# A change to a kernel

A Trainium2 kernel in raw Bass. Each change is traced through the code before it is run; then its result is given, and at the end why.

## The inputs

From the reference program:

~~~python
D_MODEL = 2048
BATCH = 1
SEQ = 256
DEPTH = 1
DEC_BATCH = 8
DEC_SEQ = 4
PAST_LEN = 2048
PAGE_SIZE = 128
HG_HEADS = 16
HG_DK = 128
HG_DV = 128
HG_CHUNK = 32
GDN_QK_HEADS = 16
GDN_V_HEADS = 32
GDN_DK = 128
GDN_DV = 128
GDN_CHUNK = 64
CONV_W = 4
D_FF = 4 * D_MODEL
NORM_EPS = 1e-6
HG_W = HG_HEADS * HG_DK
HG_VW = HG_HEADS * HG_DV
GDN_QK_W = GDN_QK_HEADS * GDN_DK
GDN_V_W = GDN_V_HEADS * GDN_DV
CONV_CH = 2 * GDN_QK_W + GDN_V_W
GDN_SCALE = GDN_DK ** -0.5
IN_SPLITS = (HG_W, HG_W, HG_VW, HG_VW, GDN_QK_W, GDN_QK_W, GDN_V_W, GDN_V_W, GDN_V_HEADS, GDN_V_HEADS, D_MODEL, D_MODEL)
N_IN = 4 * HG_W + 2 * GDN_QK_W + 2 * GDN_V_W + 2 * GDN_V_HEADS + 2 * D_MODEL
kernel_name = "hybrid_hgrn2_gdn_decoder_step"
_drawn_inputs = setup_inputs
def setup_inputs(seed: int = 0) -> dict:
    key = jax.random.key(seed)
    ks = jax.random.split(key, 24)
    f32 = jnp.float32
    def nrm(k, shape, scale):
        return jax.random.normal(k, shape, f32) * scale
    dt = jnp.exp(jax.random.uniform(ks[14], (DEPTH, GDN_V_HEADS), f32, math.log(1e-3), math.log(1e-1)))
    return {
        "x_prompt": nrm(ks[0], (BATCH, SEQ, D_MODEL), 1.0),
        "x_sample": nrm(ks[1], (DEC_BATCH, DEC_SEQ, D_MODEL), 1.0),
        "state_hgrn": nrm(ks[2], (DEPTH, DEC_BATCH, HG_HEADS, HG_DK, HG_DV), 0.5),
        "state_gdn": nrm(ks[3], (DEPTH, DEC_BATCH, GDN_V_HEADS, GDN_DK, GDN_DV), 0.1),
        "cache_conv": nrm(ks[4], (DEPTH, DEC_BATCH, CONV_W - 1, CONV_CH), 1.0),
        "c_prompt": nrm(ks[5], (BATCH, D_MODEL), 1.0),
        "c_sample": nrm(ks[6], (DEC_BATCH, D_MODEL), 1.0),
        "lb_logits": nrm(ks[7], (DEPTH + 1, HG_W), 0.1),
        "w_ada": nrm(ks[8], (DEPTH, D_MODEL, 6 * D_MODEL), 0.5 * D_MODEL ** -0.5),
        "b_ada": nrm(ks[9], (DEPTH, 6 * D_MODEL), 0.02),
        "norm_g": 1.0 + nrm(ks[10], (DEPTH, 4, D_MODEL), 0.02),
        "w_in": nrm(ks[11], (DEPTH, D_MODEL, N_IN), D_MODEL ** -0.5),
        "conv_w": nrm(ks[12], (DEPTH, CONV_W, CONV_CH), CONV_W ** -0.5),
        "A_log": jnp.log(jax.random.uniform(ks[13], (DEPTH, GDN_V_HEADS), f32, 1.0, 16.0)),
        "dt_bias": dt + jnp.log(-jnp.expm1(-dt)),
        "hg_norm_g": 1.0 + nrm(ks[15], (DEPTH, HG_DV), 0.02),
        "gdn_norm_g": 1.0 + nrm(ks[16], (DEPTH, GDN_DV), 0.02),
        "w_out_hg": nrm(ks[17], (DEPTH, HG_VW, D_MODEL), HG_VW ** -0.5),
        "w_out_gdn": nrm(ks[18], (DEPTH, GDN_V_W, D_MODEL), GDN_V_W ** -0.5),
        "w_o": nrm(ks[19], (DEPTH, D_MODEL, D_MODEL), D_MODEL ** -0.5),
        "w_up": nrm(ks[20], (DEPTH, D_MODEL, D_FF), D_MODEL ** -0.5),
        "w_down": nrm(ks[21], (DEPTH, D_FF, D_MODEL), D_FF ** -0.5),
    }
def setup_inputs(seed=0):
    import zlib
    import numpy as np
    out = dict(_drawn_inputs(seed))
    spreads = {}
    factors = {}
    for name, (base, spread) in spreads.items():
        noise = np.random.default_rng([zlib.crc32(name.encode()), seed]).standard_normal(out[name].shape)
        drawn = base * np.exp(spread * noise) if base else spread * noise
        out[name] = jnp.asarray(drawn.astype(out[name].dtype))
    for name, factor in factors.items():
        out[name] = (out[name] * factor).astype(out[name].dtype)
    return out
~~~

## The kernel

This version passes the check below. Parts that the changes do not touch are left out, as marked.

~~~python
from contextlib import ExitStack
import concourse.bass as bass
from concourse import mybir
F32 = mybir.dt.float32
F32R = mybir.dt.float32r
ALU = mybir.AluOpType
ACT = mybir.ActivationFunctionType
TABLE_SET = "natural_log_exp_and_others"
P = 128
RAW = 8
SPLIT = 4
PK = 4
AHEAD = 3
EPS = 1e-6
SIGNALS = (
# ... lines 16 to 26 left out
    "g_qw g_sw g_qws g_vtt g_vns g_vx g_dss g_s0 g_sdec g_snew g_o g_osq g_oss g_ossln "
    "g_ors g_ohi g_olo g_zexp g_z g_stored g_stored_s "
    "t_den t_out t_stored0 t_stored1 t_in0 t_in1 t_s2 t_s3 m_hi m_lo w_sum w_ss w_ln w_rs w_h w_hsq "
    "w_xin w_clear w_t2 w_xturned b_lo b_hi y_turned y_out"
).split()
COUNTS_ON = {
    "lb_exp": "x_rs", "beta_exp": "x_rs", "soft_ln": "x_rs", "soft_den": "lb_diff", "bg_made": "lb_diff",
    "g_d": "h_turned", "g_kk": "h_ds", "g_y": "h_ss", "g_uts": "h_o", "g_qn": "h_qexp", "g_nln": "h_ln",
    "g_nrs": "h_gexp", "g_nsq": "h_tok", "g_nss": "h_qden", "g_sf": "h_qrec", "g_qpt": "h_sq", "g_ex": "h_ssln", "g_wcp": "h_rs", "g_ocp": "h_e",
    "g_cden": "h_gden", "g_crec": "h_grec", "g_zden": "h_fden",
# ... lines 37 to 45 stand in the diff
MIXED_BEFORE = (0, 2, 4, 6, 10, 12, 14, 16, 16)
MIXED_PIECES = 4 * MIXED_SLABS + 16
PRO_PIECES = (2, 3, 5, 6, 8, 9, 11, 12)
# ... lines 49 to 81 left out
def hybrid_layer(nc, x_prompt, x_sample, state_hgrn, state_gdn, cache_conv, c_prompt, c_sample, lb_logits,
# ... lines 83 to 85 left out
    TP, D = x_prompt.shape[1:]
    NB, TS = x_sample.shape[:2]
    NS = NB * TS
    T = TP + NS
    KT = D // P
    HH = state_hgrn.shape[2]
    GH = state_gdn.shape[2]
    GJ = GH // 2
    HC, GC = 32, 64
# ... lines 95 to 139 left out
        before = sum(16 * MIXED_BLOCKS for stage in MIXED if stage + KT <= slab)
        return At(slab, n, slabs, before, mixed)
    ADA_LOADS = 16 * ADA_BLOCKS
    with ExitStack() as ctx:
        def scoped(stack):
            def sb(name, shape, dt=F32):
                return stack.enter_context(nc.sbuf_tensor(name, shape, dt))
            return sb
        sb = scoped(ctx)
        sg = {n: ctx.enter_context(nc.semaphore(n)) for n in SIGNALS}
# ... lines 150 to 173 left out
        ident = sb("ident", [P, P])
        ones = sb("ones", [P, P])
        smask = sb("smask", [NS, NS])
        cm4 = sb("cm4", [P, NB])
# ... lines 178 to 180 left out
        m_str_s = sb("m_str_s", [NS, NS])
# ... lines 182 to 185 left out
        tab = sb("tab", [P, GH, 34])
        with ExitStack() as front:
            sb = scoped(front)
            hmask = sb("hmask", [P, P])
# ... lines 190 to 195 stand in the diff
            bgT = sb("bgT", [P, 3, 2 * GH])
            gx = sb("gx", [P, 2, 2, GH])
            gxs = sb("gxs", [NS, NB, GH])
            bgs = sb("bgs", [P, 576])
            bge = sb("bge", [P, 3, GH])
# ... lines 201 to 236 left out
        with ExitStack() as part:
# ... lines 238 to 241 left out
            gC = sb("g_C", [P, 4, T])
            gz = sb("g_z", [P, 2, T])
            gcc = sb("g_cc", [P, 4, P])
            gtail = sb("g_tail", [P, 4, 27])
            gtk = sb("g_tk", [P, 3, P])
# ... lines 247 to 253 stand in the diff
            gqpT = sb("g_qpT", [P, 2, TP])
            gGR = sb("g_GR", [P, 2, 2, 2, P])
# ... lines 256 to 267 left out
            gPU = sb("g_PU", [P, 4, P])
            gPUs = sb("g_PUs", [NS, 2, NS])
# ... lines 270 to 280 stand in the diff
            gn1 = sb("g_n1", [P, 2, T])
            gn2 = sb("g_n2", [P, 2, T])
            gsc = sb("g_sc", [P, 2, 25])
# ... lines 284 to 302 left out
        R = {b: ctx.enter_context(nc.psum_tensor(f"bank{b}", [P, 512], F32)) for b in range(2, 8)}
# ... lines 304 to 462 left out
        def _(pe):
            mm, turn = nc.tensor.matmul, nc.tensor.transpose
# ... lines 465 to 553 left out
            def bg_steps(s):
                if s == 10:
                    pe.wait_ge(sg["bg_made"], 3)
                    for a in range(3):
                        rows_ = P if a < 2 else NS
                        last = turn(R[4][0:rows_, 64 * a:64 * a + 64], bg[:, 0, a * P:a * P + rows_], ident[0:64, 0:64])
                    last.then_inc(sg["bg_turned"], 1)
                if s == 14:
                    pe.wait_ge(sg["bg_taken"], 1)
                    pe.wait_ge(sg["consts_made"], 2)
# ... lines 564 to 570 stand in the diff
            def hgrn_steps(s, n):
                if s == 0:
                    pe.wait_ge(sg["h_decayed"], n + 1)
                    pe.wait_ge(sg["h_decayed_p"], n + 1)
                    pe.wait_ge(sg["h_new"], 8 * n)
                    pe.wait_ge(sg["h_rs"], n)
                    for a in range(2):
                        turn(R[2][:, a * P:(a + 1) * P], hX[:, 3, a * P:(a + 1) * P], ident[:, :])
                        turn(R[2][:, (2 + a) * P:(3 + a) * P], hi_[:, a * P:(a + 1) * P], ident[:, :])
                    turn(R[3][:, 0:P], hk4[:, :, :].rearrange("p g t -> p (g t)"), ident[:, :])
# ... lines 581 to 584 left out
                if s == 8:
                    pe.wait_ge(sg["h_tok"], n + 1)
                    pe.wait_ge(sg["h_spread"], n + 1)
                    pe.wait_ge(sg["h_step"], 8 * n)
# ... lines 589 to 606 left out
                if s in (15, 16):
                    first, end = ((1, 5), (5, NHC))[s - 15]
                    pe.wait_ge(sg["h_step"], 8 * n + end - 1)
# ... lines 610 to 635 left out
            pe.wait_ge(sg["h_ohi"], HH)
# ... lines 637 to 639 left out
            def delta_first(s, j):
# ... lines 641 to 646 left out
                if s in (16, 24):
                    k = (s - 16) // 8
                    pe.wait_ge(sg["g_nsq"], EARLIER + 2 * j + k + 1)
                    pe.wait_ge(sg["g_qn"], EARLIER + 2 * j + k)
                    pe.wait_ge(sg["g_halo"], j + 1)
                    pe.wait_ge(sg["g_vt"], EARLIER + j)
                    mm(R[7][:, 0:T], ones[:, :], gns[:, 0, :], start=True, stop=True).then_inc(sg["g_nss"], 1)
                if s == 30:
                    pe.wait_ge(sg["g_qn"], EARLIER + 2 * j + 2)
# ... lines 656 to 658 left out
                    mm(R[4][0:NS, 0:2 * NS], gC[:, 1, TP:T], gC[:, 0:2, TP:T], start=True, stop=True).then_inc(sg["g_kk"], 1)
                if s == 31:
# ... lines 661 to 668 left out
                    mm(R[4][0:NS, 448:512], m_str_s[:, :], gGRs[:, 1].rearrange("p e s -> p (e s)"), start=True,
                       stop=True).then_inc(sg["g_d"], 1)
                if s == 42:
                    pe.wait_ge(sg["g_c"], 4 * (j + 1))
                    pe.wait_ge(sg["g_qn"], EARLIER + 2 * j + 2)
# ... lines 674 to 676 left out
                    pe.wait_ge(sg["g_st"], 4 * j)
                    for k in range(4):
# ... lines 679 to 685 stand in the diff
                    for k in range(4):
                        last = turn(R[7][0:27, k * P:(k + 1) * P], gtail[:, k, :], ident[:, :])
                    last.then_inc(sg["g_tail_turned"], 1)
            def delta_second(s, n, halos):
                if s == 1:
                    pe.wait_ge(sg["g_qp"], n + 1)
                    pe.wait_ge(sg["g_tokv"], EARLIER + n + 1)
# ... lines 693 to 711 left out
                if s in UT:
                    l = UT.index(s) + 1
# ... lines 714 to 719 stand in the diff
                        last = mm(R[2][:, p * P:(p + 1) * P], gT[:, p, :], gPU[:, p, :], start=True, stop=True)
                    if l == 1:
# ... lines 722 to 724 left out
                if s == 8:
                    pe.wait_ge(sg["g_unew"], 5 * n + 1)
                    pe.wait_ge(sg["g_tokd"], EARLIER + n + 1)
# ... lines 728 to 733 left out
                if s in (9, 10, 11, 12):
                    if s == 9:
                        pe.wait_ge(sg["g_qw"], n + 1)
                        pe.wait_ge(sg["g_s0"], 32 * (n + 1))
                    for i in range(*((0, 5), (5, 8), (8, 11), (11, 2 * NB))[s - 9]):
                        e, b = i // NB, i % NB
                        last = mm(R[4][:, 64 * e + 8 * b:64 * e + 8 * b + 8], gS0[:, e, b, :],
                                  gQW[:, e, b].rearrange("p k t -> p (k t)"), start=True, stop=True)
                    if s == 12:
                        last.then_inc(sg["g_sw"], 1)
# ... lines 744 to 750 stand in the diff
                    pe.wait_ge(sg["g_vx"], 2 * n + e + 1)
                    pe.wait_ge(sg["g_qws"], n + 1)
# ... lines 753 to 759 stand in the diff
                    pe.wait_ge(sg["g_unew"], 5 * n + 5)
                    pe.wait_ge(sg["g_tnew"], 4 * n + 4)
# ... lines 762 to 767 left out
                    last.then_inc(sg["g_w"], 1)
                if s in DS:
# ... lines 770 to 773 left out
                    a, col = c // 2, 2 * P * (c % 2)
# ... lines 775 to 778 left out
                if s in WS:
# ... lines 780 to 783 left out
                    rows_ = slice(0, GC if c == 2 else P)
# ... lines 785 to 789 left out
                if s == 37:
# ... lines 791 to 793 left out
                    pe.wait_ge(sg["g_vt"], EARLIER + n + 1)
# ... lines 795 to 887 left out
        def _(act):
# ... lines 889 to 914 left out
            for c in range(ADA_BLOCKS):
                for l in range(8):
# ... lines 917 to 926 left out
                    if (c, l) == (1, 4):
                        act.wait_ge(sg["pro_act"], 3)
                        f(xss[:, 1, :], xss[:, 0, :], ACT.Ln, scale=1.0 / D, bias=eps[:, :]).then_inc(sg["pro_act"], 1)
                        act.wait_ge(sg["pro_act"], 4)
                        f(xss[:, 2, :], xss[:, 1, :], ACT.Exp, scale=-0.5).then_inc(sg["x_rs"], 1)
                        act.wait_ge(sg["lb_diff"], 1)
                        f(lbx[:, 2:4, :], lbx[:, 0:2, :], ACT.Exp).then_inc(sg["lb_exp"], 1)
                    if c > 2 and c % 2 == 1 and l in (0, 2, 4, 6):
                        a_out(4 * (c // 2 - 1) + l // 2)
            def split_hi(at, k):
# ... lines 937 to 940 left out
                f(whi[:, s], raw[:, r], ACT.Copy).then_inc(sg["hi_made"], 1)
            def slab_done(at, k):
                act.wait_ge(sg["piece_used"], at.slab_end(k))
            def mod_out(at, k, q):
                if at.mixed and (k, q) == (MIXED_SLABS - 1, 2):
                    act.wait_ge(sg["piece_used"], at.pieces_before(at.piece(k, q)))
                    f(mod_rows[at.slab0][:, 0:AW], R[4][0:2 * NC, :], ACT.Copy).then_inc(sg["ada_rows"], 1)
# ... lines 948 to 964 left out
            def bg_steps(s):
                if s == 1:
                    slab_done(pos(S_BG), 0)
                    f(bg[0:GH, 1, :], acc[0][0:GH, 0:T], ACT.Exp, scale=-1.0).then_inc(sg["beta_exp"], 1)
                if s == 3:
                    act.wait_ge(sg["acc_free0"], 1)
                    f(bg[GH:2 * GH, 2, :], bg[GH:2 * GH, 1, :], ACT.Abs).then_inc(sg["soft_exp"], 1)
                    act.wait_ge(sg["soft_exp"], 1)
                    f(bg[GH:2 * GH, 3, :], bg[GH:2 * GH, 2, :], ACT.Exp, scale=-1.0)
                    f(bgc[GH:2 * GH, 2:3], bgc[GH:2 * GH, 1:2], ACT.Exp).then_inc(sg["soft_exp"], 1)
                if s == 5:
                    act.wait_ge(sg["soft_den"], 2)
                    f(bg[GH:2 * GH, 2, :], bg[GH:2 * GH, 4, :], ACT.Ln).then_inc(sg["soft_ln"], 1)
# ... lines 978 to 984 stand in the diff
                    f(bgs[:, 192:576], R[3][:, 0:384], ACT.Exp).then_inc(sg["chunk_exp"], 1)
            def sigmoid(buf, out, exp_done, log_done, result):
# ... lines 987 to 989 left out
                f(out, buf, ACT.Exp, scale=-1.0).then_inc(result, 1)
            def hgrn_own(at, s, i):
                if s == 8:
                    slab_done(at, 0)
                    act.wait_ge(sg[f"acc_free{at.bank(1)}"], at.drained(1))
                    f(he[:, :], acc[at.bank(0)][:, 0:T], ACT.Exp, scale=-1.0).then_inc(sg["h_qexp"], 1)
                    sigmoid(he[:, :], he[:, :], (sg["h_qexp"], i + 1), (sg["h_qden"], i + 1), sg["h_qrec"])
                if s == 16:
                    slab_done(at, 1)
                    act.wait_ge(sg[f"acc_free{at.bank(0)}"], at.drained(0) + 1)
                    f(he[:, :], acc[at.bank(1)][:, 0:T], ACT.Exp,
                      scale=-1.0).then_inc(sg[f"acc_free{at.bank(1)}"], 1)
# ... lines 1002 to 1006 left out
                if s == 22:
                    act.wait_ge(sg["h_diff"], i + 1)
                    act.wait_ge(sg["h_new"], 8 * i)
# ... lines 1010 to 1014 left out
                    f(hE[:, 3, :], hD[:, 1, :], ACT.Exp).then_inc(sg["h_e"], 1)
                if s == 24:
# ... lines 1017 to 1019 left out
                    f(hi_[:, :], acc[at.bank(2)][:, 0:T], ACT.Copy).then_inc(sg[f"acc_free{at.bank(2)}"], 1)
                if s == 32:
                    slab_done(at, 3)
                    act.wait_ge(sg["h_f"], i + 1)
                    f(he[:, :], acc[at.bank(3)][:, 0:T], ACT.Exp, scale=-1.0).then_inc(sg["h_gexp"], 1)
                    sigmoid(he[:, :], he[:, :], (sg["h_gexp"], i + 1), (sg["h_gden"], i + 1), sg["h_grec"])
            def hgrn_prev(s, n):
                if s == 1:
# ... lines 1028 to 1031 left out
                    f(hst[:, :, :], R[3][:, 0:2 * P].rearrange("p (k d) -> p k d", d=P), ACT.Copy).then_inc(sg["h_tok"], 1)
# ... lines 1033 to 1036 left out
                if s == 20:
                    act.wait_ge(sg["h_ss"], n + 1)
                    act.wait_ge(sg["h_t1"], n)
                    f(hse[:, :], R[4][:, 0:T], ACT.Ln, scale=1.0 / P, bias=eps[:, :]).then_inc(sg["h_ssln"], 1)
                    act.wait_ge(sg["h_ssln"], n + 1)
                    f(hrs[:, :], hse[:, :], ACT.Exp, scale=-0.5).then_inc(sg["h_rs"], 1)
                if s == 23:
                    act.wait_ge(sg["h_out"], n + 1)
                    f(ohi[:, n, :] if isinstance(n, int) else ohi[:, bass.ds(n, 1), :].squeeze(1), hof[:, :], ACT.Copy).then_inc(sg["h_ohi"], 1)
# ... lines 1046 to 1056 left out
            def gate(at, k, g, pairs):
                slab_done(at, k)
                act.wait_ge(sg["t_out"], atleast0(g - 1))
                f(pa[:, k % 2, :], acc[at.bank(k)][:, 0:T], ACT.Exp,
                  scale=-1.0).then_inc(sg[f"acc_free{at.bank(k)}"], 1)
# ... lines 1062 to 1081 left out
            def delta_own(at, s, j):
                if s == 5:
                    act.wait_ge(sg["g_tap"], 4 * j)
                    for k, (first, mul, size) in enumerate(((0, 1, 1), (GJ, 1, 1), (2 * GJ, 2, 2))):
                        src = taps[:, :, first + j * mul:first + j * mul + size] if isinstance(j, int) else \
                            taps[:, :, bass.ds(first + j * mul, size)]
# ... lines 1088 to 1093 stand in the diff
                    f(gGRs[:, :].rearrange("p k e s -> p (k e s)"), R[4][0:NS, 384:512], ACT.Exp).then_inc(sg["g_ex"], 1)
                if s in (8, 16, 24, 32):
# ... lines 1096 to 1099 left out
                    f(gU[:, k, 3:3 + TP], src[:, 0:TP], ACT.Copy)
                    f(sample_of(gU[:, k, :], TS)[:, :, 3:], src[:, TP:T].rearrange("p (b t) -> p b t", t=TS),
                      ACT.Copy).then_inc(sg[f"acc_free{at.bank(k)}"], 1)
                if s in (12, 20, 28, 36):
# ... lines 1104 to 1107 left out
                    f(gce[:, 0:CW], gca[:, 0:CW], ACT.Exp, scale=-1.0).then_inc(sg["g_cexp"], 1)
                    m = 4 * j + k + 1
                    sigmoid(gce[:, 0:CW], gce[:, 0:CW], (sg["g_cexp"], m), (sg["g_cden"], EARLIER + m), sg["g_crec"])
                if s in (14, 22):
# ... lines 1112 to 1114 left out
                    f(gns[:, 0, :], gC[:, k, :], ACT.Square).then_inc(sg["g_nsq"], 1)
                if s in (17, 25):
# ... lines 1117 to 1120 left out
                    f(R[7][:, 0:T], gns[:, 1, :], ACT.Exp, scale=-0.5).then_inc(sg["g_nrs"], 1)
                if s == 43:
                    act.wait_ge(sg["g_tail_turned"], j + 1)
                    act.wait_ge(sg["g_tail_stored"], 96 * j)
                    f(gto[:, :, :], R[7][0:27, :].rearrange("p (k d) -> p k d", d=P), ACT.Copy).then_inc(sg["g_tail_out"], 1)
                if s == 45:
# ... lines 1127 to 1130 left out
                    for a in range(3):
                        m = P if a < 2 else NS
                        for e in range(2):
                            last = f(gqp[0:m, a, e, :], R[3][0:m, a * P:(a + 1) * P], ACT.Copy, scale=gsc[0:m, e, a:a + 1])
                    last.then_inc(sg["g_qp"], 1)
                if s in (42, 48):
                    k = (s - 42) // 6
                    slab_done(at, 4 + k)
                    act.wait_ge(sg["g_c"], 4 * j + 4)
                    act.wait_ge(sg["g_z"], 2 * j + k)
# ... lines 1141 to 1146 stand in the diff
            def delta_prev(s, n, slot):
                if s == 1:
                    act.wait_ge(sg["g_qk_turned"], n + 1)
                    for e in range(2):
                        bank = (R[6], R[5])[e]
                        f(gqpT[:, e, :], bank[:, 0:TP], ACT.Copy)
                        last = f(gQW[:, e, :, 0, :], bank[:, TP:T].rearrange("p (b t) -> p b t", t=TS), ACT.Copy)
# ... lines 1154 to 1156 left out
                if s in PU:
# ... lines 1158 to 1160 left out
                    if l == 1:
                        last = f(gPUs[:, :, :], R[5][0:NS, 0:2 * NS].rearrange("p (e s) -> p e s", s=NS), ACT.Copy)
                    last.then_inc(sg["g_pucp"], 1)
                if s == 8:
                    act.wait_ge(sg["g_uts"], EARLIER + n + 1)
                    f(gQW[:, :, :, 1, :], R[7][:, 0:2 * NS].rearrange("p (e b t) -> p e b t", e=2, t=TS), ACT.Copy,
                      scale=-1.0).then_inc(sg["g_qw"], 1)
                if s == 12:
                    act.wait_ge(sg["g_sw"], n + 1)
                    act.wait_ge(sg["g_oadd"], EARLIER + n)
# ... lines 1171 to 1176 stand in the diff
                    f(gPU[:, :, :], R[3][:, :].rearrange("p (q s) -> p q s", s=P), ACT.Copy, scale=-1.0).then_inc(sg["g_wcp"], 1)
                if s in VN:
# ... lines 1179 to 1181 left out
                    f(gvn[r0:r0 + GC, a], (R[2], R[6])[a][r0:r0 + GC, 0:2 * P].rearrange("p (e v) -> p e v", v=P),
                      ACT.Copy).then_inc(sg["g_vn"], 1)
# ... lines 1184 to 1191 left out
                if s == 40:
                    act.wait_ge(sg["g_oss"], n + 1)
                    act.wait_ge(sg["g_olo"], n)
                    for e in range(2):
                        f(gn2[:, e, :], (R[7], R[4])[e][:, 0:T], ACT.Ln, scale=1.0 / P, bias=eps[:, :]).then_inc(sg["g_ossln"], 1)
                    act.wait_ge(sg["g_ossln"], 2 * n + 2)
                    f(gn1[:, :, :], gn2[:, :, :], ACT.Exp, scale=-0.5).then_inc(sg["g_ors"], 1)
                if s == 43:
                    act.wait_ge(sg["g_out"], EARLIER + n + 1)
                    f(ohi[:, bass.ds(2 * slot, 2), :] if not isinstance(slot, int) else ohi[:, 2 * slot:2 * slot + 2, :],
                      gn2[:, :, :], ACT.Copy).then_inc(sg["g_ohi"], 1)
# ... lines 1203 to 1212 left out
            def first_half(at, n):
                for k in range(MIXED_SLABS):
# ... lines 1215 to 1217 left out
                    f(pb[:, k % 2, :], acc[at.bank(k)][:, 0:T], ACT.Copy).then_inc(sg[f"acc_free{at.bank(k)}"], 1)
# ... lines 1219 to 1235 left out
            def mixed(at, n):
                for k in range(MIXED_SLABS):
# ... lines 1238 to 1242 left out
                    f(block_of(mix, 2 * n, k)[:, 0:TP], acc[at.bank(k)][:, 0:TP], ACT.Copy,
                      scale=mod_of(2, MIXED_SLABS * n + k)[:, 0:1])
# ... lines 1245 to 1293 left out
            with act.Fori(0, KT // 2) as n:
                at = ff_pos(FG - 1, n + KT // 2)
                for k in range(2):
# ... lines 1297 to 1300 left out
                    f(block_of(wsq, n, k)[:, 0:TP], block_of(mix, n, k)[:, 0:TP], ACT.Copy,
                      scale=mod_of(5, 2 * n + k)[:, 0:1]).then_inc(sg["w_hs"], 1)
# ... lines 1303 to 1310 left out
        def _(dve):
            ts, tt_, stt, rec = nc.vector.tensor_scalar, nc.vector.tensor_tensor, nc.vector.scalar_tensor_tensor, nc.vector.reciprocal
            copy, flip = nc.vector.tensor_copy, nc.vector.transpose
            MUL, ADD, SUB = ALU.mult, ALU.add, ALU.subtract
# ... lines 1315 to 1366 left out
            for c in range(ADA_BLOCKS):
                for l in range(8):
# ... lines 1369 to 1373 left out
                    if (c, l) in ((0, 1), (0, 3)):
                        rows_ = slice(NS, 2 * NS) if l == 1 else slice(2 * NS, P)
# ... lines 1376 to 1446 left out
            def bg_steps(s):
                if s == 2:
# ... lines 1449 to 1451 left out
                    ts(bg[hi2, 1, :], acc[0][hi2, 0:T], bgc[hi2, 0:1], None, ADD).then_inc(sg["acc_free0"], 1)
                    step(ts(bg[lo_, 2, :], bg[lo_, 1, :], 1.0, None, ADD))
                    step(rec(bg[lo_, 0, :], bg[lo_, 2, :]))
                if s == 4:
                    dve.wait_ge(sg["soft_exp"], 2)
                    ts(bg[hi2, 4, :], bg[hi2, 3, :], 1.0, None, ADD).then_inc(sg["soft_den"], 1)
                if s == 6:
# ... lines 1459 to 1461 left out
                    step(tt_(bg[hi2, 4, :], bg[hi2, 3, :], bg[hi2, 2, :], ADD))
                    ts(bg[hi2, 0, :], bg[hi2, 4, :], bgc[hi2, 2:3], -1.0, MUL, MUL).then_inc(sg["bg_made"], 1)
                if s == 11:
                    dve.wait_ge(sg["bg_turned"], 1)
                    step(copy(bgT[:, 0:2, :], R[4][:, 0:128].rearrange("p (a h) -> p a h", h=2 * GH)))
                    step(copy(bgT[0:NS, 2, :], R[4][0:NS, 128:192]))
                    for a in range(2):
                        for c in range(2):
# ... lines 1470 to 1475 stand in the diff
                    dve.wait_ge(sg["chunk_exp"], 1)
                    m = P if a < 2 else NS
                    sums = bgs[:, 0:128].rearrange("p (k a h) -> p k a h", k=2, a=2)[:, :, a] if a < 2 else \
                        bgs[0:NS, 128:192].rearrange("p (k h) -> p k h", k=2)
                    copy(tab[0:m, :, a], bgT[0:m, a, 0:GH])
# ... lines 1481 to 1487 stand in the diff
                if s == 31:
                    copy(tab[:, :, 18:30], bgs[:, 192:576].rearrange("p (c h) -> p h c", h=GH)).then_inc(sg["tab_made"], 1)
            def at_chunk(ap, which):
                p_, s_ = ap[:, 0:TP].rearrange("p (c t) -> p c t", t=HC), ap[:, TP:T].rearrange("p (b t) -> p b t", t=TS)
                kp, ks = (HC // 2, TS // 2) if which == "middle" else (HC - 1, TS - 1)
                return (p_[:, :, kp:kp + 1].to_broadcast([P, NHC, HC]), s_[:, :, ks:ks + 1].to_broadcast([P, NB, TS]))
            def by_chunk(ap):
                return ap[:, 0:TP].rearrange("p (c t) -> p c t", t=HC), ap[:, TP:T].rearrange("p (b t) -> p b t", t=TS)
# ... lines 1496 to 1498 left out
            def hgrn_own(at, s, i):
                if s == 9:
                    dve.wait_ge(sg["h_decayed_p"], i)
                    silu(at, 0, i, "q", hq[:, :])
                    copy(hsc[:, :], lbt[:, i, :] if isinstance(i, int) else lbt[:, bass.ds(i, 1), :].squeeze(1)).then_inc(sg["h_sc"], 1)
                if s == 17:
# ... lines 1505 to 1507 left out
                    ts(hf[:, :], he[:, :], hsc[:, 1:2], hsc[:, 0:1], MUL, ADD).then_inc(sg["h_f"], 1)
                    dve.wait_ge(sg["h_f"], i + 1)
                    ts(hk[:, :], hf[:, :], -1.0, 1.0, MUL, ADD).then_inc(sg["h_k"], 1)
                if s == 20:
                    dve.wait_ge(sg["h_ln"], i + 1)
                    nc.vector.tensor_tensor_scan(hG[:, :], reset[:, :], hlf[:, :], 0.0, MUL, ADD).then_inc(sg["h_scan"], 1)
# ... lines 1514 to 1528 left out
            def hgrn_prev(at, s, n):
# ... lines 1530 to 1540 left out
                if s in (10, 11):
# ... lines 1542 to 1545 left out
                    for c in range(4 * (s - 10), 4 * (s - 9)):
                        add = R[5 + c // 4][:, (c % 4) * P:(c % 4 + 1) * P]
                        if c == 0:
                            copy(hS[:, 0, :], add).then_inc(sg["h_step"], 1)
                        else:
                            dve.wait_ge(sg["h_step"], 8 * n + c)
                            end = c * HC + HC - 1
                            stt(hS[:, c, :], hS[:, c - 1, :], hE[:, 2, end:end + 1], add, MUL, ADD).then_inc(sg["h_step"], 1)
                if s in (13, 14):
                    dve.wait_ge(sg["h_s0"], 16 * (n + 1))
                    for b in range(4 * (s - 13), 4 * (s - 12)):
                        end = TP + b * TS + TS - 1
                        stt(hSn[:, b, :], hS0[:, b, :], hE[:, 2, end:end + 1], R[2 + b // 4][:, (b % 4) * P:(b % 4 + 1) * P],
                            MUL, ADD).then_inc(sg["h_new"], 1)
                if s == 21:
                    dve.wait_ge(sg["h_rs"], n + 1)
                    stt(ht1[:, :], R[7][:, 0:T], vec[:, 0, 6 * KT:6 * KT + 1], hrs[:, :], MUL, MUL).then_inc(sg["h_t1"], 1)
                    dve.wait_ge(sg["h_t1"], n + 1)
                    dve.wait_ge(sg["h_ohi"], n)
                    dve.wait_ge(sg[f"acc_free{at.bank(1)}"], at.drained(1))
                    tt_(hof[:, :], ht1[:, :], hsg[:, :], MUL).then_inc(sg["h_out"], 1)
                if s == 24:
                    dve.wait_ge(sg["h_ohi"], n + 1)
                    o_, h_ = (olo[:, n, :], ohi[:, n, :]) if isinstance(n, int) else \
                        (olo[:, bass.ds(n, 1), :].squeeze(1), ohi[:, bass.ds(n, 1), :].squeeze(1))
                    tt_(o_, hof[:, :], h_.bitcast(F32), SUB).then_inc(sg["h_olo"], 1)
# ... lines 1572 to 1590 left out
            def delta_clears(k):
                if k == 0:
# ... lines 1593 to 1606 stand in the diff
                if k == 3:
                    nc.vector.memset(gcc[:, :, :], 0.0)
                    nc.vector.memset(gkl[:, :, :, :, :], 0.0).then_inc(sg["g_zero"], 1)
# ... lines 1610 to 1625 left out
            def delta_own(at, s, j):
# ... lines 1627 to 1630 left out
                if s in (10, 18, 26, 34):
# ... lines 1632 to 1639 left out
                    for a in range(1, 4):
                        dve.wait_ge(sg["g_part"], 3 * (4 * j + k) + a)
                        stt(gca[:, 0:CW], gU[:, k, a:a + CW], gcw[:, k, a:a + 1], gca[:, 0:CW], MUL,
                            ADD).then_inc(sg["g_part" if a < 3 else "g_tap"], 1)
                if s in (13, 21, 29, 37):
# ... lines 1645 to 1649 left out
                    tt_(gC[:, k, TP:T].rearrange("p (b t) -> p b t", t=TS), sample_of(gca[:, :], TS)[:, :, 0:TS],
                        sample_of(gce[:, :], TS)[:, :, 0:TS], MUL).then_inc(sg["g_c"], 1)
# ... lines 1652 to 1656 left out
                if s in (19, 27):
                    k = (s - 19) // 8
                    dve.wait_ge(sg["g_nrs"], EARLIER + 2 * j + k + 1)
                    stt(gC[:, k, :], gC[:, k, :], (QSCALE, 1.0)[k], R[7][:, 0:T], MUL, MUL).then_inc(sg["g_qn"], 1)
                if s == 22:
                    dve.wait_ge(sg["g_gr"], EARLIER + j)
                    copy(gsf[:, :, :], head(tab, 2 * j, 2)[:, :, 0:9]).then_inc(sg["g_sf"], 1)
                if s == 33:
# ... lines 1665 to 1669 left out
                    dve.wait_ge(sg["g_w"], j)
# ... lines 1671 to 1693 left out
                if s == 41:
                    dve.wait_ge(sg["g_sdec"], 2 * j)
                    dve.wait_ge(sg["g_st"], 4 * j)
                    dve.wait_ge(sg["g_tokd"], EARLIER + j)
                    dve.wait_ge(sg["g_qp"], j)
                    copy(gsc[:, :, :], head(tab, 2 * j, 2)[:, :, 9:34]).then_inc(sg["g_sc"], 1)
                if s == 44:
# ... lines 1701 to 1708 stand in the diff
                            bank, col = token_place(2 + e, a)
                            last = ts(gbv[0:m, a, e, :], bank[0:m, col:col + P], gsf[0:m, e, a:a + 1], None, MUL)
                    last.then_inc(sg["g_tokv"], 1)
                if s in (42, 48):
# ... lines 1713 to 1717 left out
                    copy(gca[:, 0:T], acc[at.bank(4 + k)][:, 0:T]).then_inc(sg[f"acc_free{at.bank(4 + k)}"], 1)
                    drained(at, 4 + k)
# ... lines 1720 to 1725 stand in the diff
            UNEW = (6, 10, 12, 16, 19)
            def delta_prev(s, n, slot):
                if s == 7:
# ... lines 1729 to 1736 stand in the diff
                    dve.wait_ge(sg["g_u1"], EARLIER + n + 1)
                    dve.wait_ge(sg["g_unew"], 5 * n + l - 1)
                    if l == 1:
                        tt_(gUs[0:NS, :, :], gUs[0:NS, :, :], R[4][0:NS, 0:2 * NS].rearrange("p (e s) -> p e s", s=NS), SUB)
                    tt_(gUi[:, :, :], gUi[:, :, :], R[2][:, :].rearrange("p (q s) -> p q s", s=P), SUB).then_inc(sg["g_unew"], 1)
# ... lines 1742 to 1747 stand in the diff
                    dve.wait_ge(sg["g_sdec"], 2 * n + e + 1)
                    for a in range(2):
                        h_ = gS0[:, e, 4 * a:4 * a + 4, :]
                        last = tt_(h_, h_, R[4 + a][:, :].rearrange("p (b v) -> p b v", v=P), ADD)
# ... lines 1752 to 1771 left out
                if s == 42:
# ... lines 1773 to 1776 left out
                    stt(go[:, :, :], go[:, :, :], vec[:, 0, 6 * KT + 1:6 * KT + 2], gn1[:, :, :], MUL, MUL).then_inc(sg["g_ot1"], 1)
                    dve.wait_ge(sg["g_ot1"], EARLIER + n + 1)
                    tt_(gn2[:, :, :], go[:, :, :], gz[:, :, :], MUL).then_inc(sg["g_out"], 1)
                if s == 43:
                    dve.wait_ge(sg["g_ohi"], n + 1)
                    tt_(head(olo, 2 * slot, 2), gn2[:, :, :], head(ohi, 2 * slot, 2).bitcast(F32), SUB).then_inc(sg["g_olo"], 1)
# ... lines 1783 to 1951 left out
        def _(pool):
            pt, ps = nc.gpsimd.tensor_tensor, nc.gpsimd.tensor_scalar
            MUL, SUB = ALU.mult, ALU.subtract
# ... lines 1955 to 2102 left out
            def own(j):
# ... lines 2104 to 2107 left out
                pool.wait_ge(sg["g_tokqk"], EARLIER + j + 1)
                pool.wait_ge(sg["g_ds"], 4 * j)
                def scaled(out, m, a, col):
                    return pt(out, gtk[0:m, a, :].unsqueeze(1).to_broadcast([m, 2, P]),
                              gsc[0:m, :, col:col + 1].to_broadcast([m, 2, P]), MUL)
                for a in range(3):
                    m = P if a < 2 else NS
# ... lines 2115 to 2122 stand in the diff
                    pt(gat[:, a], gGR[:, a, 1], gQKm[:, a, :].unsqueeze(1).to_broadcast([P, 2, P]), MUL)
                pt(gats[0:NS, :, :], gGRs[:, 1], gQKms[:, :].unsqueeze(1).to_broadcast([NS, 2, NS]), MUL).then_inc(sg["g_attn"], 1)
            def level(n, l):
# ... lines 2126 to 2130 left out
                last = pt(glev[:, l % 2], gA[:, :, :], levm[:, l, :].unsqueeze(1).to_broadcast([P, 4, P]), MUL)
# ... lines 2132 to 2134 left out
            def prev(n, between=None, cache=False):
# ... lines 2136 to 2142 left out
                    store_prompt(n - 1)
                level(n, 5)
# ... lines 2145 to 2156 stand in the diff
                for e in range(2):
                    pool.dma_start(pair_of(gdn_sample, n)[e], gS0[:, e]).then_inc(sg["g_stored_s"], 16)
# ... lines 2159 to 2252 left out
~~~

## The check

Each version is built for the chip and then run in the instruction-level simulator with its race detector on. The run must end, and the outputs must be finite and agree with the reference within bounds. A version can fail by a data race, a semaphore race, a deadlock, NaN or inf, wrong values, a read of memory that it has not written, or a refusal by the build. The simulator fills memory that was never written with NaN and refuses most reads of bytes that still belong to an earlier tile. The race detector takes semaphore waits and drains, with what follows from them, as order. Queue order serves between TensorE's matmuls and transposes, except in the row-tile case below; on another engine it does not order a compute instruction's write after an earlier compute instruction's read, whatever the distance. It also counts as data races, when nothing orders them, two engines on one PSUM bank and 32-partition quadrant, reads included; two matmuls from different row tiles of one tiling mode into one bank and quadrant; and two Pool instructions in which different Q7 cores both read or both write the same 16 partitions, the cores being counted from each operand's start partition. A wait on an engine's compute instruction covers its earlier compute instructions. Most reads of SBUF or PSUM bytes last written under another tensor's name are refused, padding included.

## Change 1, to the kernel above

~~~diff
--- before.py
+++ after.py
@@ -37,9 +37,10 @@
     "g_zrec": "h_frec", "g_sc": "h_sc", "g_tokv": "h_f", "g_tokqk": "h_k", "g_a": "h_scan", "g_qkm": "h_diff",
     "g_u1": "h_decayed", "g_oadd": "h_at", "g_ot1": "h_t1", "g_out": "h_out", "g_gr": "h_spread",
     "g_tokd": "h_decayed_p", "g_vt": "h_olo", "f_hi": "m_hi", "f_lo": "m_lo", "w_t1": "t_s3", "b_tmp": "t_s2",
-    "f_sq": "b_lo", "y_stored": "c_in", "w_xcp": "g_sw", "w_hs": "g_qw", "b_a": "g_w",
+    "f_sq": "b_lo", "y_stored": "c_in", "w_xcp": "g_sw", "w_hs": "g_qw", "b_a": "g_w", "g_khi": "h_ohi", "g_klo": "h_step", "g_vlo": "h_new",
 }
 EARLIER = 16
+EARLIER8 = 8 * EARLIER
 def atleast0(count):
     return max(count, 0) if isinstance(count, int) else count
 MIXED_SLABS = 4
@@ -190,6 +191,7 @@
             reset = sb("reset", [P, T])
             cm32 = sb("cm32", [P, P // HC])
             cm4w = sb("cm4w", [P, 4 * NB])
+            mstr4 = sb("mstr4", [NS, 4, NS])
             lbt = sb("lbt", [P, HH, 2])
             bg = sb("bg", [2 * GH, 5, T])
             bgc = sb("bgc", [2 * GH, 3])
@@ -247,7 +249,9 @@
             gbv = sb("g_bv", [P, 3, 2, P])
             gbek = sb("g_bek", [P, 3, 2, P])
             gkl = sb("g_kl", [P, 2, 2, 2, P])
-            gkls = sb("g_kls", [P, 2, P])
+            gkst = sb("g_kst", [P, 2, P], F32R)
+            gvst = sb("g_vst", [P, 2, P], F32R)
+            gck4 = gvst[:, 0, :].bitcast(F32)
             gqp = sb("g_qp", [P, 3, 2, P])
             gvn = gqp
             gns = sb("g_ns", [P, 2, T])
@@ -270,11 +274,11 @@
             glevs = gPUs
             gQW = sb("g_QW", [P, 2, NB, 2, TS])
             gqws = sb("g_qws", [P, 2, NB, 2, TS])
-            guTs = sb("g_uTs", [P, 2, NS])
+            guTs = sb("g_uTs", [P, 2, 4, NS])
             gvns = sb("g_vns", [P, 2, P])
             with ExitStack() as rows_out:
                 gto = scoped(rows_out)("g_to", [27, 4, P])
-            gvX = sb("g_vX", [P, NB, P])
+            gvX = sb("g_vX", [P, NB, P], F32R)
             gS = sb("g_S", [P, 4, 2, P])
             gS0 = sb("g_S0", [P, 2, NB, P])
             go = sb("g_o", [P, 2, T])
@@ -564,7 +568,7 @@
                     mm(R[5][:, 0:64], m_incl[:, :], bgT[:, 0:2, GH:2 * GH], start=True, stop=True)
                     mm(R[5][:, 64:128], m_str[:, :], bgT[:, 0:2, GH:2 * GH], start=True, stop=True)
                     mm(R[5][0:NS, 128:160], smask[:, :], bgT[0:NS, 2, GH:2 * GH], start=True, stop=True)
-                    mm(R[5][0:NS, 160:192], m_str_s[:, :], bgT[0:NS, 2, GH:2 * GH], start=True, stop=True)
+                    mm(R[5][:, 160:192], mstr4[:, :, :].rearrange("p g t -> p (g t)"), bgT[0:NS, 2, GH:2 * GH], start=True, stop=True)
                     mm(R[3][:, 0:128], ones[:, :], gx[:, :, :, :].rearrange("p a c h -> p (a c h)"), start=True, stop=True)
                     mm(R[3][:, 128:384], ones[0:NS, :], gxs[:, :, :].rearrange("p b h -> p (b h)"), start=True,
                        stop=True).then_inc(sg["chunk_sums"], 1)
@@ -679,7 +683,10 @@
                         for a in range(3):
                             m = P if a < 2 else NS
                             bank, col = token_place(k, a)
-                            last = turn(bank[0:m, col:col + P], gC[:, k, a * P:a * P + m], ident[:, :])
+                            if (k, a) == (1, 2):
+                                turn(bank[:, col:col + P], gck4, ident[:, :])
+                            else:
+                                last = turn(bank[0:m, col:col + P], gC[:, k, a * P:a * P + m], ident[:, :])
                     last.then_inc(sg["g_turned"], 1)
                     pe.wait_ge(sg["g_tail"], j + 1)
                     pe.wait_ge(sg["g_ors"], j)
@@ -714,6 +721,7 @@
                     pe.wait_ge(sg["g_pucp"], 5 * n + l)
                     if l == 1:
                         pe.wait_ge(sg["g_t1"], n + 1)
+                        pe.wait_ge(sg["g_klo"], EARLIER8 + n + 1)
                     else:
                         pe.wait_ge(sg["g_tnew"], 4 * n + l - 1)
                     for p in range(4):
@@ -744,7 +752,7 @@
                 if s == 14:
                     pe.wait_ge(sg["g_vt"], EARLIER + n + 1)
                     for e in range(2):
-                        last = turn(R[5][0:NS, e * P:(e + 1) * P], guTs[:, e, :], ident[:, :])
+                        last = turn(R[5][:, e * P:(e + 1) * P], guTs[:, e].rearrange("p g t -> p (g t)"), ident[:, :])
                     last.then_inc(sg["g_vtt"], 1)
                 if s in (18, 22):
                     e = (s - 18) // 4
@@ -753,7 +761,7 @@
                     pe.wait_ge(sg["g_vns"], n + 1)
                     pe.wait_ge(sg["g_snew"], 2 * n + e)
                     for a in range(2):
-                        last = mm(R[4 + a][:, :], gkls[:, e, :], gvX[:, 4 * a:4 * a + 4, :].rearrange("p b v -> p (b v)"),
+                        last = mm(R[4 + a][:, :], gkst[:, e, :], gvX[:, 4 * a:4 * a + 4, :].rearrange("p b v -> p (b v)"),
                                   start=True, stop=True)
                     last.then_inc(sg["g_dss"], 1)
                 if s == 21:
@@ -978,7 +986,8 @@
                 if s == 18:
                     act.wait_ge(sg["chunk_sums"], 1)
                     f(bgs[:, 0:128], R[5][:, 0:128], ACT.Exp)
-                    f(bgs[0:NS, 128:192], R[5][0:NS, 128:192], ACT.Exp)
+                    f(bgs[0:NS, 128:160], R[5][0:NS, 128:160], ACT.Exp)
+                    f(bgs[:, 160:192], R[5][:, 160:192], ACT.Exp)
                     act.wait_ge(sg["bg_taken"], 1)
                     f(bge[:, 0:2, :], bgT[:, 0:2, GH:2 * GH], ACT.Exp)
                     f(bge[0:NS, 2, :], bgT[0:NS, 2, GH:2 * GH], ACT.Exp)
@@ -1088,6 +1097,9 @@
                         last = f(gcw[:, k:k + size, :].rearrange("p b a -> p a b"), src, ACT.Copy)
                     last.then_inc(sg["g_cw"], 1)
                 if s == 32:
+                    act.wait_ge(sg["g_qn"], EARLIER + 2 * j + 2)
+                    act.wait_ge(sg["g_dss"], 2 * j)
+                    f(gck4.rearrange("p (g t) -> p g t", t=NS), gC[:, 1, TP:T].unsqueeze(1).to_broadcast([P, 4, NS]), ACT.Copy)
                     act.wait_ge(sg["g_d"], EARLIER + j + 1)
                     for a in range(2):
                         f(gGR[:, a].rearrange("p k e s -> p (k e s)"), R[2 + a][:, :], ACT.Exp)
@@ -1141,6 +1153,11 @@
                     f(gce[:, 0:T], acc[at.bank(4 + k)][:, 0:T], ACT.Exp, scale=-1.0).then_inc(sg["g_zexp"], 1)
                 if s == 46:
                     sigmoid_z(2 * j + 1)
+                    act.wait_ge(sg["g_tokv"], EARLIER + j + 1)
+                    act.wait_ge(sg["g_dss"], 2 * j)
+                    for e in range(2):
+                        last = f(gkst[:, e, :], R[2][:, 2 * P:3 * P], ACT.Copy, scale=gsc[:, e, 5:6])
+                    last.then_inc(sg["g_khi"], 1)
             def sigmoid_z(m):
                 sigmoid(gce[:, 0:T], gce[:, 0:T], (sg["g_zexp"], m), (sg["g_zden"], EARLIER + m), sg["g_zrec"])
             VN = (22, *WS)
@@ -1171,6 +1188,7 @@
                     f(gqws[:, :].rearrange("p e b k t -> p (e b k t)"), R[4][:, 0:128], ACT.Copy).then_inc(sg["g_qws"], 1)
                 if s == 15:
                     act.wait_ge(sg["g_vtt"], n + 1)
+                    f(gvst[:, :, :], R[5][:, 0:2 * P].rearrange("p (e v) -> p e v", v=P), ACT.Copy)
                     f(gvns[0:NS, :, :], R[5][0:NS, 0:2 * P].rearrange("p (e v) -> p e v", v=P), ACT.Copy).then_inc(sg["g_vns"], 1)
                 if s == 22:
                     act.wait_ge(sg["g_w"], n + 1)
@@ -1470,6 +1488,7 @@
                             ts(gx[:, a, c, :], bgT[:, a, GH:2 * GH], cm64[:, c:c + 1], None, MUL)
                     for b in range(NB):
                         last = ts(gxs[:, b, :], bgT[0:NS, 2, GH:2 * GH], cm4[0:NS, b:b + 1], None, MUL)
+                    last = copy(mstr4[:, :, :], m_str_s[:, :].unsqueeze(1).to_broadcast([NS, 4, NS]))
                     last.then_inc(sg["bg_taken"], 1)
                 if s in (25, 27, 29):
                     a = (s - 25) // 2
@@ -1481,7 +1500,7 @@
                     copy(tab[0:m, :, 3 + a], bgT[0:m, a, GH:2 * GH])
                     stt(tab[0:m, :, 6 + a], bgT[0:m, a, 0:GH], -1.0, bge[0:m, a, :], MUL, MUL)
                     for k in range(2):
-                        copy(tab[0:m, :, 9 + 3 * k + a], sums[:, k])
+                        copy(tab[0:m, :, 9 + 3 * k + a], sums[:, k]) if (a, k) != (2, 1) else copy(tab[:, :, 14], bgs[:, 160:192])
                     for c in range(2 if a < 2 else 0):
                         ts(tab[:, :, 30 + 2 * a + c], sums[:, 1], cm64[:, c:c + 1], None, MUL)
                     step(tt_(tab[0:m, :, 15 + a], bgT[0:m, a, 0:GH], sums[:, 0], MUL))
@@ -1593,14 +1612,10 @@
                     dve.wait_ge(sg["h_olo"], HH)
                     dve.wait_ge(sg["h_stored"], 32 * HH)
                     nc.vector.memset(gU[:, :, 0:3], 0.0)
-                    for rows_ in (slice(NS, 2 * NS), slice(2 * NS, P)):
-                        nc.vector.memset(gvX[rows_, :, :], 0.0)
                 for rows_ in (slice(NS, 2 * NS), slice(2 * NS, P)) if k == 1 else ():
-                    nc.vector.memset(gkls[rows_, :, :], 0.0)
                     nc.vector.memset(gvns[rows_, :, :], 0.0)
                     nc.vector.memset(gats[rows_, :, :], 0.0)
                     nc.vector.memset(gUs[rows_, :, :], 0.0)
-                    nc.vector.memset(gtk[rows_, 2, :], 0.0)
                 for rows_ in (slice(NS, 2 * NS), slice(2 * NS, P)) if k == 2 else ():
                     for t in (gqp, gbek, gbv):
                         nc.vector.memset(t[rows_, 2, :, :], 0.0)
@@ -1701,8 +1716,7 @@
                     dve.wait_ge(sg["g_turned"], j + 1)
                     dve.wait_ge(sg["g_tokd"], EARLIER + j)
                     dve.wait_ge(sg["g_w"], j)
-                    copy(gtk[:, 0:2, :], R[2][:, 0:2 * P].rearrange("p (a d) -> p a d", d=P))
-                    copy(gtk[0:NS, 2, :], R[2][0:NS, 2 * P:3 * P]).then_inc(sg["g_tokqk"], 1)
+                    copy(gtk[:, :, :], R[2][:, 0:3 * P].rearrange("p (a d) -> p a d", d=P)).then_inc(sg["g_tokqk"], 1)
                     for e in range(2):
                         for a in range(3):
                             m = P if a < 2 else NS
@@ -1720,6 +1734,12 @@
                 if s == 46:
                     dve.wait_ge(sg["g_out"], EARLIER + j)
                     silu_z(2 * j + 1, 0)
+                if s == 47:
+                    low = slice(2 * NS, P)
+                    dve.wait_ge(sg["g_khi"], EARLIER + j + 1)
+                    for e in range(2):
+                        last = stt(gkst[low, e, :], R[2][low, 2 * P:3 * P], gsc[low, e, 5:6], gkst[low, e, :].bitcast(F32), MUL, SUB)
+                    last.then_inc(sg["g_klo"], 1)
             def silu_z(m, k):
                 dve.wait_ge(sg["g_zrec"], EARLIER + m)
                 tt_(gz[:, k, :], gca[:, 0:T], gce[:, 0:T], MUL).then_inc(sg["g_z"], 1)
@@ -1729,8 +1749,11 @@
                     silu_z(2 * n + 2, 1)
                 if s == 12:
                     dve.wait_ge(sg["g_qws"], n + 1)
-                    tt_(guTs[:, :, :].rearrange("p e (b t) -> p e b t", t=TS), R[7][:, 64:128].rearrange("p (e b t) -> p e b t", e=2, t=TS),
-                        gqws[:, :, :, 1, :], ADD).then_inc(sg["g_vt"], 1)
+                    for e in range(2):
+                        last = tt_(guTs[:, e].rearrange("p g (b t) -> p g b t", t=TS),
+                                   R[7][:, 64 + e * NS:64 + (e + 1) * NS].rearrange("p (b t) -> p b t", t=TS).unsqueeze(1)
+                                   .to_broadcast([P, 4, NB, TS]), gqws[:, e, :, 1, :].unsqueeze(1).to_broadcast([P, 4, NB, TS]), ADD)
+                    last.then_inc(sg["g_vt"], 1)
                 if s in UNEW:
                     l = UNEW.index(s) + 1
                     dve.wait_ge(sg["g_ut"], 5 * n + l)
@@ -1742,6 +1765,11 @@
                     if l < 5:
                         dve.wait_ge(sg["g_unew"], 5 * n + l)
                         flip(gT[:, :, :].rearrange("p q s -> p (q s)"), gUi[:, :, :].rearrange("p q s -> p (q s)")).then_inc(sg["g_tnew"], 1)
+                if s == 17:
+                    dve.wait_ge(sg["g_vns"], n + 1)
+                    for rows_ in (slice(NS, 2 * NS), slice(3 * NS, P)):
+                        last = tt_(gvst[rows_, :, :], R[5][rows_, 0:2 * P].rearrange("p (e v) -> p e v", v=P), gvst[rows_, :, :].bitcast(F32), SUB)
+                    last.then_inc(sg["g_vlo"], 1)
                 if s in (19, 23):
                     e = (s - 19) // 4
                     dve.wait_ge(sg["g_dss"], 2 * n + e + 1)
@@ -2115,8 +2143,8 @@
                     scaled(gbek[0:m, a], m, a, 6 + a)
                 for a in range(2):
                     for c in range(2):
-                        scaled(gkl[:, a, c], P, a, 21 + 2 * a + c)
-                scaled(gkls[0:NS], NS, 2, 5).then_inc(sg["g_tokd"], 1)
+                        last = scaled(gkl[:, a, c], P, a, 21 + 2 * a + c)
+                last.then_inc(sg["g_tokd"], 1)
                 pool.wait_ge(sg["g_qkm"], EARLIER + j + 1)
                 pool.wait_ge(sg["g_o"], j)
                 for a in range(2):
@@ -2145,12 +2173,12 @@
                 pool.wait_ge(sg["g_sw"], n + 1)
                 for e in range(2):
                     pt(gS0[:, e], gS0[:, e], gsc[:, e, 13:21].unsqueeze(2).to_broadcast([P, NB, P]), MUL).then_inc(sg["g_sdec"], 1)
-                pool.wait_ge(sg["g_vns"], n + 1)
+                pool.wait_ge(sg["g_vlo"], EARLIER8 + n + 1)
                 pool.wait_ge(sg["g_tail_stored"], 96 * (n + 1))
                 for e in range(2):
                     pool.wait_ge(sg["g_dss"], 2 * n + e)
-                    pt(gvX[0:NS, :, :], gvns[0:NS, e, :].unsqueeze(1).to_broadcast([NS, NB, P]),
-                       cm4[0:NS, :].unsqueeze(2).to_broadcast([NS, NB, P]), MUL).then_inc(sg["g_vx"], 1)
+                    pt(gvX[:, :, :], gvst[:, e, :].bitcast(F32).unsqueeze(1).to_broadcast([P, NB, P]),
+                       cm4[:, :].unsqueeze(2).to_broadcast([P, NB, P]), MUL).then_inc(sg["g_vx"], 1)
                 if between:
                     between()
                 pool.wait_ge(sg["g_snew"], 2 * n + 2)
~~~

### Trace

1. Hunks, in order.
- COUNTS_ON: `g_khi` on `h_ohi`, `g_klo` on `h_step`, `g_vlo` on `h_new`; `EARLIER8` = 128.
- New `mstr4` [32,4,32] in the front scope.
- `gkls` replaced by `gkst`, `gvst` [128,2,128] F32R; `gck4` is an F32 view of `gvst[:,0,:]`.
- `guTs` grows to [128,2,4,32]; `gvX` becomes F32R.
- PE `bg_steps`: R[5][:,160:192] over 128 partitions from `mstr4`.
- PE s=42: turn (1,2) reads `gck4`.
- PE UT l=1: waits `g_klo`.
- PE s=14: R[5] transposes over 128 partitions.
- PE s=18/22: stationary operand is `gkst`.
- ACT `bg_steps`: Exp split.
- ACT own s=32 writes `gck4`; own s=46 reads R[2], writes `gkst`, increments `g_khi`.
- ACT prev s=15 writes `gvst` from R[5].
- DVE: `mstr4` filled; `tab[:, :, 14]` on 128 rows; memsets of `gvX`, `gkls`, `gtk` removed; `gtk` copied whole.
- DVE own s=47 (`gkst` low part, `g_klo`), prev s=12 (`guTs` ×4), prev s=17 (`gvst` low part, `g_vlo`).
- Pool: `g_tokd` moved; `gvX` on 128 rows after `g_vlo`.

2. Semaphore bases. NHC = 256/32 = 8. `h_step` gains 8 per head (c = 0..7) and `h_new` 8 per head (b = 0..7): 16 × 8 = 128 = `EARLIER8`. `h_ohi` gains 1 per head: 16 = `EARLIER`. For j=0 `g_khi` waits 17 and `g_klo` 129; for j=15, 32 and 144. Could new increments satisfy old waits? ACT's and DVE's new increments come from the same engines as the old ones, and PE passes `h_ohi >= HH` before the delta phase, while `g_khi` follows `g_turned` of PE. The counts agree.

3. Front phase. `mstr4` as lhsT is [32,128], rhs [32,32], output [128,32]. It is written before `bg_taken`, which PE s=14 waits on. `bgs[:,160:192]` precedes the `chunk_exp` increment on ACT, which DVE waits on before the `tab` copy. Column 14 = 9+3+2, and `gsc` column 5 = tab column 9+5 = 14. All 128 rows are now defined. `m_str_s` must be written before DVE s=11; its writer is left out.

4. `gck4` write (ACT own s=32, j). Earlier users of `gvst`: pool's `gvX` products of prev(j-1). `g_dss >= 2j` follows PE's waits on `g_vx >= 2(j-1)+2`, which covers pool e=1, and pool waited on `g_vlo`. For j=0 the wait is 0 with no earlier user. PE s=42 reads it: `g_c >= 4(j+1)` comes from DVE s=37, behind ACT's sigmoid at s=36, issued after s=32; the DVE wait itself is in left-out lines. A wait on an ACT instruction covers its earlier ones. `gck4` shares the name `g_vst`, so no name conflict arises.

5. `last` at s=42. The final turn is (3,2), which still assigns `last`. `token_place` is left out; the DVE copy of `R[2][:,0:3P]` places k=1 at R[2] columns 0..383, so (1,2) fills 256:384 on 128 rows. The removed `gtk` memset is replaced by a full write. The waits `h_olo`, `h_stored` stay in `delta_clears(0)`.

6. ACT own s=46 on bank R[2]. Can DVE read R[2] at the same time? `g_tokv >= 17+j` is incremented by the last instruction of DVE s=44, covering the `gtk` copy. DVE s=47 waits `g_khi`, so its R[2] read follows ACT's. PE's next printed R[2] write, UT l=1, waits `g_klo`. PE s=1 of `delta_second` has left-out targets. `gsc` is written at DVE s=41, before `g_tokv`. The previous PE read of `gkst` is closed by `g_dss >= 2j`. DVE s=47 has SBUF inputs starting at partition 64 and one PSUM input, which is legal.

7. `gvst` write at ACT prev s=15. `g_vtt >= n+1` is a PE instruction after turn (1,2) of own(n), so the `gck4` read is covered. The next `gck4` write is at s=32 behind `g_dss`. `gvst` is copied before the `g_vns` increment, so DVE s=17 follows both R[5] reads of ACT.

8. R[5] after DVE s=17. PE s=18 writes R[4], R[5] after `g_vx >= 2n+1`; pool waits `g_vlo` first, so the DVE read is ordered. A PE write to R[5] between s=14 and s=18 is not printed. The s=17 rows 32:64 and 96:128 start on quadrants. Blocks: k = hi,hi,lo,lo; v = hi,lo,hi,lo; the contraction gives the full product provided `cm4` repeats every 32 rows. `cm4` is [128,8]; its writer is left out, so rows 32..127 cannot be checked here.

9. Pool `gvX` product. Operands all start at partition 0 and span 128, so each core keeps its own 16 partitions. Between e=0 and e=1, `g_dss >= 2n+1` orders the overwrite. `gvX` shares bytes with `gto` (scope closed just before); `g_tail_stored >= 96(n+1)` remains before the write. ACT's next `gto` write at s=43 of j=n+1 waits `g_tail_turned`, a PE instruction after the s=22 read. `gto` covers rows 0:27, inside what pool already rewrote. All 128 rows are written under `g_vX` before PE reads, replacing the memset.

10. Same-engine DVE order at s=12. `guTs` was read by PE s=14 of n-1; `g_qws` follows `g_sw` of PE n, which closes it. Two instructions write disjoint e halves. R[7] is read where it was before.

11. Deadlock. ACT s=46 waits DVE s=44; DVE s=47 waits ACT s=46; PE UT l=1 of n waits DVE s=47 of j=n, the preceding slab group. ACT s=32 waits PE s=22 of prev. Pool waits DVE s=17, which needs ACT s=15 only; DVE s=19 waits `g_dss`, later. DVE s=46 waits `g_zrec` from ACT's sigmoid at s=46, issued before the new waits. No cycle appears in the printed steps.

12. Operand types. `gkst` and `gvX` are both F32R in the s=18/22 matmul, each written with an F32R output by ACT, DVE or pool. Bytes of `gvst` are written as F32 through `gck4` and read as F32 by a transpose, and `gvst` is never an F32R matmul operand. Whether GpSimd may write an F32R output, the Trainium skill does not say. If the simulator does not round F32R, lo parts are 0 and the sum is unchanged.

13. Space per partition: `gkls` 1024 out, `gkst`+`gvst` 2048 in, `guTs` 256→1024: +1792 bytes; `mstr4` +512 in the front scope. The total cannot be formed.

14. `gsc` overwrite. ACT s=46 of j reads `gsc`; DVE s=41 of j+1 rewrites it. DVE s=47 of j waited `g_khi`, so ACT's read is closed. DVE's own s=47 read needs a semaphore chain: `g_klo` → PE UT → PE s=8..12 `g_sw` → pool `g_sdec`, and s=41 waits `g_sdec >= 2(j+1)`. PE's `g_klo` wait at the first UT step precedes s=12, since DVE's l=1 step is s=6. Ordered.

15. Weighing. No printed line gives a certain fault. Open risks are SBUF space, the F32R pool output, the unseen rows of `cm4`, and unseen PE writes to R[2] early in `delta_second`. The riskiest new access is the late read of R[2] at ACT s=46 and DVE s=47, closed by `pe.wait_ge(sg["g_klo"], EARLIER8 + n + 1)`. The forecast is a pass.

Verdict before the run: it passes the check (chance of passing: 57 in 100).

### Result

The version passed the check.

## Why change 1 passed

A near version failed with a data race:

~~~text
PsumBankConflict: PSUM bank conflict (core 0): Activation READ(bank2) and the earlier DVE READ(bank2) both use PSUM bank 2, partitions 0-31, and nothing orders them: the earlier instruction is DVE instruction #1383 and engine Activation is only synchronized with DVE instructions through #1379.
Prior Instruction I-14825 : DVE TensorScalarPtr out=[dt.float32@g_bv_set:[[768, 128], [1, 128]]] in=[dt.float32@bank2_set+384:[[512, 128], [1, 128]], dt.float32@g_sf_set:[[18, 128], [1, 1]]] op0=AluOpType.mult reverse0=False op1=AluOpType.bypass reverse1=False apply_transpose=False is_tensor_scalar_addr=False is_scalar_tensor_tensor=False is_tensor_tensor_scan=False negate_second_output=False 
[cut]
~~~

From that version to this one:

~~~diff
--- before.py
+++ after.py
@@ -1146,8 +1146,4 @@
                             last = f(gqp[0:m, a, e, :], R[3][0:m, a * P:(a + 1) * P], ACT.Copy, scale=gsc[0:m, e, a:a + 1])
                     last.then_inc(sg["g_qp"], 1)
-                    act.wait_ge(sg["g_dss"], 2 * j)
-                    for e in range(2):
-                        last = f(gkst[:, e, :], R[2][:, 2 * P:3 * P], ACT.Copy, scale=gsc[:, e, 5:6])
-                    last.then_inc(sg["g_khi"], 1)
                 if s in (42, 48):
                     k = (s - 42) // 6
@@ -1158,4 +1154,9 @@
                 if s == 46:
                     sigmoid_z(2 * j + 1)
+                    act.wait_ge(sg["g_tokv"], EARLIER + j + 1)
+                    act.wait_ge(sg["g_dss"], 2 * j)
+                    for e in range(2):
+                        last = f(gkst[:, e, :], R[2][:, 2 * P:3 * P], ACT.Copy, scale=gsc[:, e, 5:6])
+                    last.then_inc(sg["g_khi"], 1)
             def sigmoid_z(m):
                 sigmoid(gce[:, 0:T], gce[:, 0:T], (sg["g_zexp"], m), (sg["g_zden"], EARLIER + m), sg["g_zrec"])
@@ -1734,4 +1735,5 @@
                     dve.wait_ge(sg["g_out"], EARLIER + j)
                     silu_z(2 * j + 1, 0)
+                if s == 47:
                     low = slice(2 * NS, P)
                     dve.wait_ge(sg["g_khi"], EARLIER + j + 1)
~~~

The weakest place is the new ScalarE read `f(gkst[:, e, :], R[2][:, 2 * P:3 * P], ...)`, which shares bank 2 with VectorE's reads at `s == 44`. The deciding rule stands in the message and in the Trainium skill, "PSUM — Partial Sum Buffer": two engines on one bank and quadrant collide, read against read and at disjoint columns too.

The near version issued this copy at `s == 45`, adding only the `g_dss` wait. Its message names I-14825, a `ts` into `g_bv` reading `bank2_set+384`, columns 384 to 511. The ScalarE instruction is cut off; the `gkst` copy of columns 256 to 383 is the only ScalarE read of bank 2 that the change adds and the only ScalarE read that the diff moves. ScalarE was synchronized through #1379, short of #1383.

This version issues the copy at `s == 46` behind `act.wait_ge(sg["g_tokv"], EARLIER + j + 1)`: 17 for j = 0, 32 for j = 15. `g_tokv` rides on the last `ts(gbv...)` of `s == 44`, so it covers every `gbv` read and the `gtk` copy. VectorE's next read of `R[2]` waits on `g_khi`, and TensorE's `UT` write at `l == 1` waits on `g_klo`. Before the change, ScalarE had no printed read of `R[2]` at these steps. A chip run: not run.

The trace in hindsight. The forecast was right. Step 6 decided it with the `g_tokv` wait, though it named only the `gtk` copy; the near version's message shows the conflicting read was a `gbv` one, which the same increment covers. Step 15 named the `g_klo` wait as the closing line, which orders TensorE's write of `R[2]` but not ScalarE's read after VectorE's reads at `s == 44`.

Steps 3, 4, 5, 6, 8 and 14 rested on left-out lines: the writer of `m_str_s`, the waits before `g_c`, `token_place`, early TensorE targets, the rows of `cm4`, and `UT`. The pass settles, for the build and simulator, SBUF space, the F32R output on GpSimd and unprinted writes to `R[2]` and `R[5]`. Of rows 32 to 127 of `cm4` it shows that they are written and finite. It does not show that they repeat every 32 rows, since every product on those rows carries a lo part.

To carry over. When a change adds a ScalarE read of a PSUM bank that VectorE also reads, list every VectorE read of that bank and quadrant, other columns included, and check that the wait covers the last of them, as when its semaphore rides on that read or on a later VectorE compute instruction. Then check that the next reader and the next TensorE write of the bank wait for the new read.
